# A change to a kernel

A Trainium2 kernel in raw Bass. Each change is traced through the code before it is run; then its result is given, and at the end why.

## The inputs

From the reference program:

~~~python
D_MODEL = 2048
BATCH = 1
SEQ = 256
DEPTH = 1
N_MIXERS = 2
N_HEADS = 16
HEAD_DIM = 128
N_KV_GROUPS = 4
HEADS_PER_GROUP = N_HEADS // N_KV_GROUPS
CMP_BLOCK = 32
CMP_STRIDE = 16
CMP_HIDDEN = 2 * HEAD_DIM
SEL_BLOCK = 64
SEL_TOPK = 16
WINDOW = 512
Q_BLOCK = 128
N_GATES = 3
KV_WIDTH = N_KV_GROUPS * HEAD_DIM
NSA_IN_COLS = N_HEADS * HEAD_DIM + 6 * KV_WIDTH + N_GATES * N_HEADS
REL_BUCKETS = 32
REL_MAX_DIST = 128
SSM_GROUP = 16
SSM_GROUPS = D_MODEL // SSM_GROUP
SSM_STATE = 64
D_FF = ((8 * D_MODEL + 2) // 3 + 255) // 256 * 256
N_NSA_LAYERS = (DEPTH + N_MIXERS - 1) // N_MIXERS
N_S5_LAYERS = DEPTH // N_MIXERS
RMS_EPS = 1e-6
NEG_INF = -1e30
FORCE_SCORE = 1e9
MIX_WIDTH = D_MODEL
BLOCK = 128
EPS = 1e-6
SWA_HEADS = 16
SWA_KV_HEADS = 2
SWA_HEAD_DIM = 64
SWA_GROUP = SWA_HEADS // SWA_KV_HEADS
WINDOW_2 = 128
MLA_HEADS = 8
MLA_Q_RANK = 384
MLA_KV_RANK = 128
MLA_NOPE_DIM = 128
MLA_ROPE_DIM = 64
MLA_V_DIM = 128
MLA_QK_DIM = MLA_NOPE_DIM + MLA_ROPE_DIM
def setup_inputs(seed=0):
    out = dict(first_inputs(seed))
    for name, value in second_inputs(seed + 1).items():
        if name != "x":
            out[name + "_2"] = value
    return out
def setup_inputs(seed=0):
    import zlib
    import numpy as np
    out = dict(_drawn_inputs(seed))
    spreads = {}
    factors = {'mix_norm_g': 7.388,
     'ffn_norm_g': 4.024,
     'final_norm_g': 2.806,
     'cmp_pos_k': 8.0,
     'b_mod_2': 3.729,
     'attn_norm_g_2': 8.0,
     'swa_sinks_2': 45.867,
     'rel_bias_2': 3.033,
     'mla_q_norm_g_2': 8.0,
     'mla_kv_norm_g_2': 8.0,
     'mlp_norm_g_2': 6.159,
     'final_norm_g_2': 7.775}
    for name, (base, spread) in spreads.items():
        noise = np.random.default_rng([zlib.crc32(name.encode()), seed]).standard_normal(out[name].shape)
        drawn = base * np.exp(spread * noise) if base else spread * noise
        out[name] = __import__('jax').numpy.asarray(drawn.astype(out[name].dtype))
    for name, factor in factors.items():
        out[name] = (out[name] * factor).astype(out[name].dtype)
    return out
~~~

## The kernel

This version passes the check below. Parts that the changes do not touch are left out, as marked.

~~~python
import math
from collections import deque
import numpy as np
import concourse.bass as bass
from concourse import mybir
F32 = mybir.dt.float32
F32R = mybir.dt.float32r
ALU = mybir.AluOpType
ACT = mybir.ActivationFunctionType
AX_X = mybir.AxisListType.X
S = 256
D = 2048
KT = D // 128
# ... lines 14 to 16 left out
EPS = 1e-6
NRAW = 4
KB = 1024
# ... lines 20 to 56 left out
CMP = [("c", 0, 0, 0, 256)]
class Plan:
    def __init__(self):
        self.slabs, self.chunks, self.parts, self.order = [], [], [], []
# ... lines 61 to 70 stand in the diff
    def queue(self, *together):
        for i in range(max(len(s["list"]) for s in together)):
            for s in together:
                if i < len(s["list"]):
                    n = len(self.chunks)
                    _, _, nk, last = s["list"][i]
                    self.chunks.append(s["list"][i])
# ... lines 78 to 91 left out
    def uses(self, unit, *banks):
        for b in banks:
            self.bank_turn[unit, b] = self.bank_count[b]
            self.bank_count[b] += 1
    def put(self, *unit):
        self.order.append(unit)
# ... lines 98 to 101 left out
def make_plan():
    P = Plan()
    slab, queue, put = P.slab, P.queue, P.put
    w = "nsa_w_in"
    nsa = {kind: [slab(kind, i, w, 0, KT, c + 256 * i, 256, WIDE, "h1") for i in range(2)]
           for kind, c in (("kc", 2048), ("vc", 2560), ("ks", 3072), ("kw", 4096))}
    nsa["vs"] = slab("vs", 0, w, 0, KT, 3584, 512, TOK512, "h1")
    nsa["gl"] = slab("gl", 0, w, 0, KT, 5040, 128, [("f", 0, 0, 0, S)], "h1")
# ... lines 110 to 116 stand in the diff
    first["list"] = [(first, k, n, k == 12) for k, n in ((0, 2), (2, 2), (4, 4), (8, 4), (12, 4))]
    second["list"] = [(second, k, 4, k == 12) for k in (0, 4, 8, 12)]
# ... lines 119 to 122 left out
    queue(nsa["vs"])
# ... lines 124 to 128 left out
    def down(kind, w, row0, kts, x, pair=False):
# ... lines 130 to 140 left out
    ffn1, P.down1_end = [], []
    for s0, n in ((0, 12), (12, 10)):
# ... lines 143 to 150 left out
        P.down1z_up = len(P.parts)
        ffn1.append((up, down("down1" if s0 == 0 else "down1z", "ffn_w_out", 2 * s0, 2 * n, "hid1")))
        for s in ffn1[-1][1]:
            s["hid0"] = s0
        P.down1_end.append(len(P.parts))
    ffn1_end = len(P.parts)
    W = "w_in_2"
    sl_qa = [slab("qa", i, W, 0, KT, 256 * i, 256, WIDE, "h4", per=4) for i in range(2)]
# ... lines 159 to 171 stand in the diff
           for j in range(4)]
    for s in uq + ukv:
        queue(s)
    out2 = down("out2", "w_out_2", 0, KT, "h5", True)
    out2_end = len(P.parts)
    ffn2, P.down2_end = [], []
# ... lines 178 to 190 left out
    P.chunk_at, P.laid = {}, {}
    for n, (s, k, nk, _) in enumerate(P.chunks):
        P.chunk_at[n] = P.laid.get(s["w"], 0)
        P.laid[s["w"]] = P.chunk_at[n] + 128 * nk * s["nc"]
    P.nsa_end, P.out1_end, P.ffn1_end, P.in2_end, P.out2_end = nsa_end, out1_end, ffn1_end, in2_end, out2_end
# ... lines 196 to 212 left out
    side, later, every = deque(), [], []
# ... lines 214 to 216 left out
    normed = {"h4": 0, "h6": 0}
    flushing = []
    gemvs = deque((p, j) for p in range(6) for j in range(16))
    def unit(*u):
        P.uses(u, *BANKS_OF.get(u[0], ()))
        if u[0] == "ssq":
# ... lines 223 to 229 stand in the diff
        if u[0] == "rowcast":
            have["row"] = u[1]
            if u[1] == 1:
                put("rowkeep", 1)
        if u == ("rstd", 0):
            have["rstd"] = True
# ... lines 236 to 302 left out
        elif x in ("h2", "h3", "h5"):
# ... lines 304 to 314 left out
        which = {"down1z": "h4", "out2": "h6", "down2z": None}[s["kind"]]
# ... lines 316 to 338 left out
        kind, m0 = s["kind"], s["arg"]
# ... lines 340 to 347 left out
        if kind in ("kc", "vc", "ks", "kw", "q"):
# ... lines 349 to 373 left out
    P.part_of = part_of
# ... lines 375 to 379 left out
        s, k, nk, last = P.chunks[n]
# ... lines 381 to 461 left out
    P.split_no, P.put_no = {}, {}
# ... lines 463 to 465 left out
    P.hl_free = hl_free
# ... lines 467 to 543 left out
    st["rate"] = 0.8
# ... lines 545 to 556 stand in the diff
    st["rate"] = 2
# ... lines 558 to 568 left out
    def wait_ge(self, sem, v):
        if v > self.seen.get(sem.num, 0):
            self.seen[sem.num] = v
            self.e.wait_ge(sem, v)
def build(nc, A, out):
    P = make_plan()
    ORDER, SLABS, CHUNKS, PARTS = P.order, P.slabs, P.chunks, P.parts
# ... lines 576 to 579 left out
    for n, (s, k, nk, last) in enumerate(CHUNKS):
        slab_end[s["i"]] = part_end[n]
    at = [BASE]
    def sem(name):
        return nc.alloc_semaphore(name)
    def sb(name, shape, dt=F32, offset=None):
        size = int(np.prod(shape[1:])) * 4
        if offset is None:
            offset = at[0]
            at[0] += (size + 31) // 32 * 32
        return nc.alloc_sbuf_tensor_at("m_" + name, shape, dt, offset=offset)
    ident = sb("ident", [128, 128])
    ones = sb("ones", [128, 128])
# ... lines 593 to 595 left out
    G2c = sb("G2c", [128, 16])
    gates = sb("gates", [128, 3, 16, 4])
    rstd = sb("rstd", [128, S])
    std = sb("std", [128, S])
    w2 = sb("w2", [128, 2, 2, 128])
    hidT = sb("hidT", [128, 2, 2, 60])
# ... lines 602 to 607 stand in the diff
    relb = sb("relb", [33, 16])
    stat = sb("stat", [128, 3, 6, 4])
    cst = sb("cst", [128, 4, 32])
    rstdc = sb("rstdc", [128, 2])
    stdc = sb("stdc", [128, 2])
    rstd2c = sb("rstd2c", [128, 2])
# ... lines 614 to 621 left out
    X = sb("X", [128, 2, D], offset=big_at)
# ... lines 623 to 627 left out
    acc_at = at[0]
# ... lines 629 to 631 left out
    def un(name, shape, kb, dt=F32):
        return sb(name, shape, dt, offset=U + int(kb * KB))
# ... lines 634 to 638 left out
    vs = un("vs", [128, 2, 512], 24)
    vw = un("vw", [128, 2, 512], 28)
# ... lines 641 to 648 left out
    ZHL = [un(f"ZHL{i}", [128, 32, 2, 60], 32 * i, F32R) for i in range(2)]
# ... lines 650 to 661 left out
    SR = [un(f"SR{i}", [128, S], 72 + i) for i in range(2)]
# ... lines 663 to 665 left out
    XG = un("XG", [128, 2, D], 0)
    XGT = un("XGT", [128, KT, S], 16)
    qaT = un("qaT", [128, 8, S], 0)
    Kpad = un("Kpad", [128, 2, 2, S], 8)
# ... lines 670 to 688 stand in the diff
    JUNK2 = sb("JUNK2", [128, 512], offset=acc_at + 6 * KB)
    JUNK3 = un("JUNK3", [128, 512], 20)
    GROW2 = sb("GROW2", [128, D], offset=acc_at)
    region = [nc.alloc_psum_tensor(f"region{i}", [128, 2, 512], F32) for i in range(2)]
    bank = {i: nc.alloc_psum_tensor(f"bank{i}", [128, 512], F32) for i in range(4, 8)}
    ss = bank[6][:, 0:S]
    gate_rows = [nc.dram_tensor(n, [D], F32, kind="Internal").ap() for n in ("gate_out2", "gate_down2")]
    toep = [nc.dram_tensor(n, [16, 384], F32, kind="Internal").ap() for n in ("toepA", "toepB")]
    cols, bmod, posT = consts[:, 0:100], consts[:, 100:196], consts[:, 196:260]
    g_mix, g_ffn, g_fin, g_att2, g_mlp2, g_fin2 = [cols[:, 16 * i:16 * i + 16] for i in range(6)]
    gq, gkv = cols[:, 96:99], cols[:, 99:100]
# ... lines 700 to 703 left out
    l_biasA, l_biasB, l_rope, l_out = sem("l_biasA"), sem("l_biasB"), sem("l_rope"), sem("l_out")
    l_xrows, l_crow = sem("l_xrows"), sem("l_crow")
    l_row = [sem(n) for n in ("l_row_final", "l_row_out2", "l_row_down2", "l_row_final2")]
    l_gate = [sem("l_gate_out2"), sem("l_gate_down2")]
    p_first = sem("p_first")
    p_part, p_ssq, p_toep, p_gates, p_cmpturn = [sem(n) for n in (
        "p_part", "p_ssq", "p_toep", "p_gates", "p_cmpturn")]
    p_kcc, p_vcc, p_cscore, p_cturn, p_scores, p_turn, p_values, p_vrows, p_latent, p_xturn, p_row = [sem(n) for n in (
        "p_kcc", "p_vcc", "p_cscore", "p_cturn", "p_scores", "p_turn", "p_values", "p_vrows", "p_latent", "p_xturn", "p_row")]
    b_out = {b: sem(f"b_out{b}") for b in range(4, 8)}
# ... lines 714 to 727 stand in the diff
    o_step, o_sr, o_zero = sem("o_step"), sem("o_sr"), sem("o_zero")
    free_sem = {0: r_out[0], 1: r_out[1], "x": v_x}
    def halves(s):
        return [region[s["reg"]][:, b, :] for b in range(2)]
    def left(s):
        return region[s["reg"]][:, :, 0:S]
    def right(s):
        return region[s["reg"]][:, :, S:2 * S]
    def by_token(t, n):
        a = t[:, :]
        return bass.AP(tensor=a.tensor, offset=a.offset, ap=[list(a.ap[0]), [0, n], [1, S]])
# ... lines 739 to 744 left out
    def two(b):
        return b[:, :].rearrange("p (m s) -> p m s", m=2)
    def name_slab(kind, arg=0):
        return next(s for s in SLABS if s["kind"] == kind and s["arg"] == arg)
    def freed(kind, arg=0):
        s = name_slab(kind, arg)
        return free_sem[s["free"][0]], s["free"][1]
    def ready(kind, arg=0):
# ... lines 753 to 756 left out
    def filled(unit, b):
        return P.bank_turn[unit, b] + 1
# ... lines 759 to 762 left out
    def tensor_program(e):
# ... lines 764 to 767 left out
        def bank_empty(unit, b):
            w.wait_ge(b_out[b], turn_no(unit, b))
        def tile_of(s, kx):
# ... lines 771 to 788 left out
            elif x in ("h4", "h6"):
                w.wait_ge(a_norm, kx + (1 if x == "h4" else 17))
                w.wait_ge(v_norm, kx + (1 if x == "h4" else 17))
                xh, xl = HI[:, kx, :], LO[:, kx, :]
            elif x in ("hid1", "hid2"):
# ... lines 794 to 799 left out
                else:
# ... lines 801 to 807 stand in the diff
            tiles = [tile_of(s, k + kk) for kk in range(a, z)]
# ... lines 809 to 812 left out
            for i, (xh, _) in enumerate(tiles):
                for _, c, b, off, width in s["groups"]:
                    stop = fin and turn == 1 and i == z - a - 1
                    if pairs:
                        mm = e.matmul(region[s["reg"]][:, b, :], hi[:, i, c:c + 128],
                                      both[:, k + a + i, :, :].rearrange("p a s -> p (a s)"), start=k + a + i == 0, stop=stop,
                                      skip_group_check=True)
                    else:
                        mm = e.matmul(region[s["reg"]][:, b, 0:S], lo[:, i, c:c + 128], xh, start=False, stop=stop,
                                      skip_group_check=True)
            if turn == 1:
                mm.then_inc(p_part, 1)
        def weights(n, kk, half=0):
            s, k, nk, last = CHUNKS[n]
# ... lines 827 to 846 left out
            for g, (kind, c, b, off, width) in enumerate(s["groups"]):
# ... lines 848 to 863 left out
                for i, (wv, xv) in enumerate(((wh, xh), (wh, xl), (wl, xh))):
# ... lines 865 to 871 left out
                    mm = e.matmul(o, lhs, rhs, start=start and i == 0, stop=fin and i == 2, skip_group_check=True)
# ... lines 873 to 877 left out
        def scores(i):
            w.wait_ge(b_out[4], turn_no(("scores", i), 4))
            w.wait_ge(b_out[5], turn_no(("scores", i), 5))
            if i < 16:
# ... lines 882 to 885 left out
                pairs = [lambda blk, n, kT=kT: [(qT[:, i, 128 * blk:128 * blk + 128], kT[:, g, 0:n])] for kT in (ksT, kwT)]
            elif i < 24:
# ... lines 888 to 902 stand in the diff
                    for j, (lhs, rhs) in enumerate(pr):
                        mm = e.matmul(bk[:, o:o + n], lhs, rhs, start=j == 0, stop=j == len(pr) - 1, skip_group_check=True)
            mm.then_inc(p_scores, 1)
# ... lines 906 to 913 left out
        def values(i):
# ... lines 915 to 918 left out
            mm = []
# ... lines 920 to 950 left out
        def rows_turned(which, m0, halves=(0, 1)):
# ... lines 952 to 963 left out
        for name, *arg in ORDER:
# ... lines 965 to 1020 left out
            elif name == "vcc":
                bank_empty(("vcc",), 5)
                for g in range(4):
                    for k in range(2):
                        mm = e.matmul(bank[5][0:15, 128 * g:128 * g + 128], hidT[:, 1, k, 15 * g:15 * g + 15], w2[:, 1, k, :],
                                      start=k == 0, stop=k == 1, skip_group_check=True)
                mm.then_inc(p_vcc, 1)
            elif name == "cscore":
# ... lines 1029 to 1032 left out
                for b in range(2):
                    for i in range(4):
                        n = 15 * (4 * b + i)
                        mm = e.matmul(bank[6][:, n:n + 15], qT[:, 4 * g + i, 128 * b:128 * b + 128], kccT[:, 15 * g:15 * g + 15],
                                      start=n == 0, stop=True, skip_group_check=True)
                mm.then_inc(p_cscore, 1)
            elif name == "cturn":
                g, = arg
                w.wait_ge(v_cp, g + 1)
                bank_empty(("cturn", g), 6)
                e.transpose(bank[6][:, 0:128], Pc[:, 0, :, :], ident[:, :])
                e.transpose(bank[6][:, 128:256], Pc[:, 1, :, :], ident[:, :]).then_inc(p_cturn, 1)
            elif name == "vrows":
                w.wait_ge(*freed("ka"))
                bank_empty(("vrows",), 5)
# ... lines 1048 to 1059 stand in the diff
            return v_gained, m0 // 2 + h + 1
        return v_x, name_slab("out1" if which == "h3" else "out2", m0)["x0"] + h + 1
    def product_no(x, m):
        return (m + 1 if m < 2 else m // 2 + 2) + (9 if x == "h6" else 0)
    def turned_no(which, m0):
        return {"h3": 0, "h4": 4, "h6": 8}[which] + m0 // 4 + 1
# ... lines 1066 to 1092 left out
        n = load_no[what, index]
        return RAW[n % NRAW], l_raw[n % NRAW], 16 * (n // NRAW + 1)
# ... lines 1095 to 1101 stand in the diff
        e.dma_start(consts[:, 0:16], A["columns"][:, 0:16]).then_inc(l_gain, 16)
        e.dma_start(consts[:, 16:260], A["columns"][:, 16:260]).then_inc(l_consts, 16)
        w.wait_ge(v_set, 1)
# ... lines 1105 to 1117 stand in the diff
                return
            w.wait_ge(p_part, slab_end[s["i"]])
            if kind in ("vs", "vw"):
                w.wait_ge(v_rstd, 1)
                dst = vs if kind == "vs" else vw
                if kind == "vs":
                    w.wait_ge(l_table[0], 16)
                e.activation(dst[:, 0, :], reg[0][:, :], ACT.Copy, scale=rstdc[:, 0:1])
                e.activation(dst[:, 1, :], reg[1][:, :], ACT.Copy, scale=rstdc[:, 1:2]).then_inc(out_sem, 1)
# ... lines 1127 to 1144 left out
            elif kind == "glu":
# ... lines 1146 to 1148 left out
                e.activation(quarter_of(HT, h), right(s), ACT.Copy).then_inc(a_right, 1)
            elif kind == "relu":
                h = s["hid"]
                w.wait_ge(p_values, 32)
# ... lines 1153 to 1181 stand in the diff
                i, = arg
                w.wait_ge(l_gain, 16)
                w.wait_ge(l_x[i], 16)
                for m in range(*XTILES[i]):
                    ins = e.activation(HI[:, m, :], xT[:, m, :], ACT.Copy, scale=g_mix[:, m:m + 1])
                ins.then_inc(a_h1, 1)
            elif name == "split":
                u, = arg
                n, a, z = PARTS[u]
                ncol = CHUNKS[n][0]["nc"]
# ... lines 1192 to 1204 left out
            elif name == "square":
# ... lines 1206 to 1209 left out
                e.activation(SQ[j % 2][:, :, :], xT[:, 4 * j:4 * j + 4, :], ACT.Square).then_inc(a_sq, 1)
# ... lines 1211 to 1213 left out
            elif name == "toep":
                w.wait_ge(p_toep, 1)
                e.activation(R16a[:, :], bank[5][0:16, 0:384], ACT.Copy).then_inc(b_out[5], 1)
                e.activation(R16b[:, :], bank[7][0:16, 0:384], ACT.Copy).then_inc(b_out[7], 1)
            elif name == "rstd":
                r, = arg
# ... lines 1220 to 1241 stand in the diff
                for b in range(2):
                    for br in range(3):
                        o = gates[:, br, :, b] if br == 0 else gates[:, 1, :, 2 * (1 - b) + br - 1]
                        src = bank[5][:, 128 * b + 80 + 16 * br:128 * b + 96 + 16 * br]
                        ins = e.activation(o, src, ACT.Sigmoid, scale=rstdc[:, b:b + 1])
# ... lines 1247 to 1253 stand in the diff
                        ins = e.activation(Vpad2[:, kv, par, :, 64 * par:64 * par + 64], src[:, :, 64 * kv:64 * kv + 64], ACT.Copy)
                ins.then_inc(b_out[5], 1)
            elif name == "zsplit":
                kv, = arg
                w.wait_ge(o_z, kv + 1)
                e.activation(ZHL[kv][:, :, 0, :], Z[:, :, :], ACT.Copy).then_inc(a_zhi, 1)
            elif name == "cmpend":
                kv, = arg
                w.wait_ge(p_part, slab_end[f"cmp{kv}"])
                e.activation(ZR[kv][0:120, :], bank[4][0:120, 0:256], ACT.Copy).then_inc(b_out[4], 1)
            elif name == "cmpturn":
                kv, = arg
                w.wait_ge(p_cmpturn, kv + 1)
                e.activation(hidT[:, kv, :, :], block_sums(1), ACT.Copy).then_inc(a_cright, 1)
            elif name == "gelu":
                kv, = arg
# ... lines 1270 to 1381 left out
            elif name == "final":
                m0, = arg
                w.wait_ge(v_rstd, 2)
                for h in range(2):
                    ins = e.activation(X[:, h, 128 * m0:128 * m0 + 512], XG[:, h, 128 * m0:128 * m0 + 512], ACT.Copy,
                                       scale=rstdc[:, h:h + 1])
                ins.then_inc(a_final, 1)
            elif name == "norm":
                x, m = arg
                w.wait_ge(v_ht, product_no(x, m))
                w.wait_ge(p_part, P.ffn1_end if x == "h4" else P.out2_end)
                sh = mod[:, m:m + 1] if x == "h4" else mod[:, 48 + m:49 + m]
                e.activation(HI[:, m, :], HT[m % 8 // 4][:, m % 4, :], ACT.Identity, bias=sh).then_inc(a_norm, 1)
            elif name == "warm":
                e.activation(spare[:, :], epsc[:, :], ACT.Sqrt)
            elif name == "stat4":
                h, = arg
                w.wait_ge(v_stat, 4 + h)
# ... lines 1400 to 1406 stand in the diff
                w.wait_ge(v_store, 3 * h + 2)
                e.dma_start(out_rows[:, h, 512:1024], YROW[:, h, 512:1024]).then_inc(l_out, 16)
    def vector_program(e):
        w = Waits(e)
# ... lines 1411 to 1416 stand in the diff
        def step(ins):
            ins.then_inc(v_step, 1)
# ... lines 1419 to 1435 stand in the diff
            if kind in ("out1", "down1", "down1z"):
                w.wait_ge(l_xrows, 16)
                w.wait_ge(a_sumsq, {"out1": 0, "down1": 8, "down1z": 8}[kind])
                w.wait_ge(p_xturn, {"out1": 0, "down1": 4, "down1z": 4}[kind])
                for h in hs:
                    e.tensor_tensor(X[:, h, c], reg[h][:, :], X[:, h, c], ALU.add).then_inc(v_x, 1)
            else:
# ... lines 1443 to 1446 left out
                else:
                    w.wait_ge(l_row[2], 16)
                    w.wait_ge(a_sumsq, 32)
                    w.wait_ge(p_xturn, 12)
                for h in hs:
                    e.tensor_tensor(GATED[:, h, :], reg[h][:, :], GROW[:, c], ALU.mult).then_inc(v_gmul, 1)
                for h in hs:
                    n_gated[0] += 1
                    w.wait_ge(v_gmul, n_gated[0])
# ... lines 1456 to 1462 stand in the diff
                w.wait_ge(a_right, s["wide"])
            if kind in ("kc", "vc", "ks", "kw", "q"):
                dst = feat_tiles(s)
                e.tensor_tensor(dst, left(s), dst, ALU.add).then_inc(out_sem, 1)
            elif kind == "qa":
                dst = feat_tiles(s)
                e.scalar_tensor_tensor(dst, left(s), 0.125, dst, ALU.mult, ALU.add).then_inc(out_sem, 1)
# ... lines 1470 to 1475 left out
                w.wait_ge(out_sem, s["free"][1])
                w.wait_ge(b_out[6], filled(("rowcast", 1), 6))
                e.tensor_tensor(sa, sa, by_token(rstd, 2), ALU.mult).then_inc(v_scaled, 1)
            elif kind == "glu":
# ... lines 1480 to 1482 left out
                w.wait_ge(out_sem, s["free"][1])
# ... lines 1484 to 1486 left out
                e.tensor_tensor(ht, ht, quarter_of(SA, h), ALU.mult).then_inc(v_hid, 1)
            elif kind == "relu":
                h = s["hid"]
                sa = quarter_of(SA, h)
                e.tensor_tensor(sa, left(s), sa, ALU.add).then_inc(out_sem, 1)
                w.wait_ge(out_sem, s["free"][1])
                w.wait_ge(a_hid, h - 3)
                w.wait_ge(v_hidlo, h - 3)
# ... lines 1495 to 1508 stand in the diff
                i, = arg
# ... lines 1510 to 1516 left out
            elif name == "split":
                u, = arg
                n, a, z = PARTS[u]
                ncol = CHUNKS[n][0]["nc"]
# ... lines 1521 to 1537 left out
            elif name == "feat":
                s = SLABS[arg[0]]
                dst = feat_tiles(s)
                w.wait_ge(r_out[s["reg"]], s["free"][1])
                w.wait_ge(v_rstd, 1)
                e.scalar_tensor_tensor(dst, dst, 128.0 ** -0.5 if s["kind"] == "q" else 1.0, by_token(rstd, 2), ALU.mult,
                                       ALU.mult).then_inc(v_feat, 1)
            elif name == "hid":
# ... lines 1546 to 1550 left out
                e.tensor_tensor(lo, quarter_of(HT, h), hi.bitcast(F32), ALU.subtract).then_inc(v_hidlo, 1)
            elif name == "rstd":
                r, = arg
                w.wait_ge(*sum_read(r))
# ... lines 1555 to 1572 stand in the diff
                raw, landing, value = raw_of("g", (p, j))
# ... lines 1574 to 1576 left out
                e.tensor_tensor_reduce(out=raw[:, :], in0=raw[:, :], in1=CROW[:, :], scale=1.0, scalar=bmod[:, c:c + 1],
                                       op0=ALU.mult, op1=ALU.add, accum_out=mod[:, c:c + 1]).then_inc(v_mod, 1)
            elif name == "zsplit":
                kv, = arg
                w.wait_ge(o_z, kv + 1)
                w.wait_ge(a_zhi, kv + 1)
                e.tensor_tensor(ZHL[kv][:, :, 1, :], Z[:, :, :], ZHL[kv][:, :, 0, :].bitcast(F32), ALU.subtract).then_inc(v_zlo, 1)
            elif name == "cmpturn":
                kv, = arg
# ... lines 1586 to 1636 left out
            elif name == "soft1":
# ... lines 1638 to 1644 left out
                else:
                    w.wait_ge(a_sumsq, 24)
                if i < 16:
                    w.wait_ge(l_biasA, 64)
                elif i < 24:
                    w.wait_ge(l_biasB, 16)
# ... lines 1651 to 1656 stand in the diff
                        table = biasA[:, i, :] if i < 16 else biasB[:, 2 * (i - 16) + br, :]
                        bias = from_right(table, 255, 256) if blk else from_right(table, 127, 128)
                    else:
# ... lines 1660 to 1666 stand in the diff
                w.wait_ge(b_out[4], filled(("scores", i), 4))
                some = slice(0, 4) if i < 24 else slice(0, 3, 2)
                e.tensor_scalar(stt[:, 1, some], stt[:, 0, some], -1.0, None, ALU.mult).then_inc(v_nm, 1)
                if 16 <= i < 24:
                    w.wait_ge(v_nm, i + 1)
                    e.tensor_tensor(stt[:, 4, :], stt[:, 1, :], SK[:, i - 16, :], ALU.add).then_inc(v_sk, 1)
# ... lines 1673 to 1776 left out
            elif name == "norm":
# ... lines 1778 to 1793 left out
                if n:
                    r = 2 if x == "h4" else 3
                    root = by_token(rstd, n)
                    if m < 2:
                        w.wait_ge(p_row, r)
                        root = bank[6][:, 0:S].rearrange("p (m s) -> p m s", m=1)
                    else:
                        w.wait_ge(b_out[6], filled(("rowcast", r), 6))
                    w.wait_ge(b_out[4 + first % 4 // 2], filled(("xturn", x, first // 4 * 4), 4 + first % 4 // 2))
                    if first >= 8:
                        w.wait_ge(a_norm, base + first - 6)
                        w.wait_ge(v_norm, base + first - 6)
                    e.tensor_tensor(HT[first % 8 // 4][:, first % 4:first % 4 + n, :], XGT[:, first:first + n, :], root,
                                    ALU.mult).then_inc(v_ht, 1)
                if m > 0 and m != 2:
                    low(m - 1)
                if m == KT - 1:
# ... lines 1811 to 1817 stand in the diff
                    e.tensor_scalar(y, y, rstdc[:, h:h + 1], None, ALU.mult).then_inc(v_store, 1)
    def gpsimd_program(e):
# ... lines 1820 to 1838 left out
        for name, *arg in ORDER:
# ... lines 1840 to 1881 left out
            elif name == "gate":
                p, = arg
                w.wait_ge(v_mod, 16 * p + 16)
                dst = gate_rows[p // 3]
# ... lines 1886 to 1901 left out
            elif name == "qrzero":
                w.wait_ge(v_ht, product_no("h4", 15))
                e.dma_start(cosT[:, :], A["c_cos"]).then_inc(l_rope, 16)
                e.dma_start(causal[:, :], A["c_causal"]).then_inc(l_rope, 16)
                e.dma_start(sinT[:, :], A["c_sin"]).then_inc(l_rope, 16)
# ... lines 1907 to 1916 stand in the diff
        w = Waits(e)
        for n, (what, index) in enumerate(P.loads):
# ... lines 1919 to 1929 left out
            if what == "w":
                s, k, nk, _ = CHUNKS[index]
                cells = nk * s["nc"]
                src, dst = chunk_of(A[s["w"]], P.chunk_at[index], cells), raw[:, 0:cells]
            else:
                p, j = index
                src, dst = A["w_mod_2"][16 * p + j], raw[:, :]
# ... lines 1937 to 1964 left out
def lay_out(inputs):
    arrays = {n: np.ascontiguousarray(inputs[n]) for n in IN_NAMES}
    P = make_plan()
    for name in P.laid:
        w = arrays[name][0]
# ... lines 1970 to 1976 stand in the diff
    arrays["x_rows"] = np.ascontiguousarray(arrays["x"][0].reshape(2, 128, D).transpose(1, 0, 2))
    arrays["x"] = np.ascontiguousarray(arrays["x"][0].T.reshape(KT, 128, S).transpose(1, 0, 2))
# ... lines 1979 to 1987 left out
def kernel(**inputs):
# ... lines 1989 to 1993 left out
    A = {}
    for name, a in arrays.items():
        A[name] = nc.dram_tensor(f"in_{name}", a.shape, F32, kind="ExternalInput").ap()
# ... lines 1997 to 2000 left out
~~~

## The check

Each version is built for the chip and then run in the instruction-level simulator with its race detector on. The run must end, and the outputs must be finite and agree with the reference within bounds. A version can fail by a data race, a semaphore race, a deadlock, NaN or inf, wrong values, a read of memory that it has not written, or a refusal by the build. The simulator fills memory that was never written with NaN and refuses most reads of bytes that still belong to an earlier tile.

## Change 1, to the kernel above

~~~diff
--- before.py
+++ after.py
@@ -61,10 +61,10 @@
         self.loads = []
         self.bank_turn = {}
         self.bank_count = {b: 0 for b in range(4, 8)}
-    def slab(self, kind, arg, w, row0, kts, c0, ncol, groups, x, per=None, base=0):
+    def slab(self, kind, arg, w, row0, kts, c0, ncol, groups, x, per=None, base=0, cols=None):
         per = per or max(1, min(8, 2048 // ncol))
         s = dict(tail={("down1z", 12): 1, ("out2", 12): 1, ("down2z", 12): 2}.get((kind, arg), 0), i=len(self.slabs), kind=kind, arg=arg, w=w, row0=row0, kts=kts, c0=c0, nc=ncol,
-                 groups=groups, x=x, base=base, reg=len(self.slabs) % 2)
+                 groups=groups, x=x, base=base, cols=cols or slice(c0, c0 + ncol), reg=len(self.slabs) % 2)
         s["list"] = [(s, k, min(per, kts - k), k + per >= kts) for k in range(0, kts, per)]
         self.slabs.append(s)
         return s
@@ -110,7 +110,7 @@
     nsa["vw"] = slab("vw", 0, w, 0, KT, 4608, 512, TOK512, "h1")
     nsa["q"] = [slab("q", i, w, 0, KT, 256 * i, 256, WIDE, "h1") for i in range(8)]
     cmps = [dict(i=f"cmp{kv}", kind="cmp", arg=kv, w=("cmp_w1_k", "cmp_w1_v")[kv], row0=0, kts=32, c0=0, nc=256,
-                 groups=CMP, x="z", tail=0) for kv in range(2)]
+                 groups=CMP, x="z", tail=0, cols=slice(0, 256)) for kv in range(2)]
     for s in cmps:
         s["list"] = [(s, k, 8, k == 24) for k in range(0, 32, 8)]
     first, second = nsa["kc"]
@@ -159,13 +159,19 @@
     sl_ka = slab("ka", 0, W, 0, KT, 1024, 256, [("f", 0, 0, 0, S), ("f", 128, 0, 256, S)], "h4")
     sl_qa += [slab("qa", i, W, 0, KT, 256 * i, 256, WIDE, "h4") for i in range(2, 4)]
     sl_cq = slab("cq", 0, W, 0, KT, 1280, 384, [("f", 0, 0, 0, S), ("f", 128, 0, 256, S), ("f", 256, 1, 0, S)], "h4", per=4)
-    sl_ckv = slab("ckv", 0, W, 0, KT, 1664, 192, [("f", 0, 0, 0, S), ("f", 64, 0, 256, S)], "h4")
+    sl_ckv = slab("ckv", 0, W, 0, KT, 1664, 256, [("f", 0, 0, 0, S), ("f", 128, 1, 0, S)], "h4",
+                  cols=[*range(1664, 1856), *range(1824, 1856), *range(1792, 1824)])
     queue(sl_qa[0], sl_qa[1])
     for s in (sl_ka, sl_qa[2], sl_qa[3], sl_cq, sl_ckv):
         queue(s)
     in2_end = len(P.parts)
-    uq = [slab("uq", j, "w_uq_2", 0, 3, 384 * j, 384,
-               [("f", 0, 0, 0, S), ("f", 192, 0, 256, S), ("f", 64, 1, 0, S), ("f", 256, 1, 256, S)], "cq", per=3)
+    def uq_columns(j):
+        nope = [192 * h + c for h in (2 * j, 2 * j + 1) for c in range(128)]
+        rope = [192 * h + 128 + c for h in (2 * j, 2 * j + 1) for c in range(64)]
+        return nope + rope + [c ^ 32 for c in rope]
+    uq = [slab("uq", j, "w_uq_2", 0, 3, 0, 512,
+               [("f", 0, 0, 0, S), ("f", 128, 0, 256, S), ("f", 256, 1, 0, S), ("f", 384, 1, 256, S)], "cq", per=3,
+               cols=uq_columns(j))
           for j in range(4)]
     ukv = [slab("ukv", j, "w_ukv_2", 0, 1, 512 * j, 512,
                 [("f", 0, 0, 0, S), ("f", 256, 0, 256, S), ("v0", 0, 1, 0, 256), ("v1", 0, 1, 256, 256)], "ckv", per=1)
@@ -223,7 +229,7 @@
             if u[1] == 0:
                 P.uses(("sum", 0), 6)
         elif u[0] == "latent":
-            P.uses(("sum", 3 + u[1]), 6)
+            P.uses(("sum", 3), 6)
         put(*u)
         if u[0] == "xturn" and u[1] == "h3":
             have["h3"] = u[2] + 4
@@ -545,12 +551,9 @@
     attention(16, 0, 8, False, "h5")
     run(*sl_qa[2:4])
     run(sl_cq)
-    put("latsq", 0)
-    later.append(("latent", 0))
     run(sl_ckv)
     flush("h5")
-    put("latsq", 1)
-    later.append(("latent", 1))
+    later.append(("latent",))
     run(*uq)
     drain()
     run(*ukv)
@@ -602,6 +605,9 @@
     kccT = sb("kccT", [128, 60])
     epsc = sb("epsc", [128, 1])
     eps2c = sb("eps2c", [128, 1])
+    eps192c = sb("eps192c", [128, 1])
+    stdl = sb("stdl", [128, 4])
+    rstdl = sb("rstdl", [128, 4])
     sinkr = sb("sinkr", [128, 16])
     SK = sb("SK", [128, 8, 4])
     rela = sb("rela", [33, 16])
@@ -670,19 +676,18 @@
     Vpad2 = un("Vpad2", [128, 2, 2, 2, 128], 12)
     CQH = un("CQH", [128, 4, S], 16, F32R)
     CQL = un("CQL", [128, 4, S], 20, F32R)
-    krp = un("krp", [128, S], 24)
     SP2 = [un(f"SP2_{i}", [128, 768], 64 + 3 * i) for i in range(3)]
     PT2 = [un("PT2_0", [128, 2, 384], 73), un("PT2_1", [128, 2, 384], 25)]
-    ropeX, ropeT, ropeU = [sb(n, [128, 2, S], offset=acc_at + 2 * KB * i) for i, n in enumerate(("ropeX", "ropeT", "ropeU"))]
+    ropeT, ropeU = [sb(n, [128, S], offset=acc_at + KB * i) for i, n in enumerate(("ropeT", "ropeU"))]
     vT2 = un("vT2", [128, S], 31)
     causal = un("causal", [128, S], 28)
     cosT = un("cosT", [128, S], 29)
     sinT = un("sinT", [128, S], 30)
     biasB = un("biasB", [128, 16, S], 32)
-    CQ = un("CQ", [128, 4, S], 48)
     CSQ = un("CSQ", [128, 4, S], 52)
     qnT = un("qnT", [128, 8, S], 48)
-    qrT = un("qrT", [128, 8, S], 56)
+    qrT = un("qrT", [128, 4, S], 56)
+    KRpad = un("KRpad", [128, 2, S], 60)
     knT = un("knT", [128, 8, S], 32)
     vb = un("vb", [128, 2, 1024], 40)
     YROW = un("YROW", [128, 2, D], 48)
@@ -714,14 +719,14 @@
     r_out = [sem("r_out0"), sem("r_out1")]
     a_h1, a_hi, a_right, a_cact, a_cexp, a_exp, a_hsplit, a_h3, a_silu, a_hid = [sem(n) for n in (
         "a_h1", "a_hi", "a_right", "a_cact", "a_cexp", "a_exp", "a_hsplit", "a_h3", "a_silu", "a_hid")]
-    a_std, a_norm, a_sumsq, a_final, a_latsq, a_lathi, a_rope, a_kv, a_q, a_put, a_store = [sem(n) for n in (
-        "a_std", "a_norm", "a_sumsq", "a_final", "a_latsq", "a_lathi", "a_rope", "a_kv", "a_q", "a_put", "a_store")]
+    a_std, a_norm, a_sumsq, a_final, a_lat, a_vb, a_q, a_put, a_store = [sem(n) for n in (
+        "a_std", "a_norm", "a_sumsq", "a_final", "a_lat", "a_vb", "a_q", "a_put", "a_store")]
     v_set, v_h1, v_feat, v_scaled, v_lo, v_x, v_mod, v_rstd, v_vzero, v_pc0, v_cmp, v_cp = [sem(n) for n in (
         "v_set", "v_h1", "v_feat", "v_scaled", "v_lo", "v_x", "v_mod", "v_rstd", "v_vzero", "v_pc0", "v_cmp", "v_cp")]
     v_nm, v_sk, v_step, v_p, v_hsplit, v_h3, v_hid, v_hidlo, v_ht, v_norm, v_gained, v_stat, v_spread = [sem(n) for n in (
         "v_nm", "v_sk", "v_step", "v_p", "v_hsplit", "v_h3", "v_hid", "v_hidlo", "v_ht", "v_norm", "v_gained", "v_stat", "v_spread")]
-    v_gates, v_sinks, v_lat, v_latlo, v_rope, v_ropeout, v_gmul, v_yg, v_store = [sem(n) for n in (
-        "v_gates", "v_sinks", "v_lat", "v_latlo", "v_rope", "v_ropeout", "v_gmul", "v_yg", "v_store")]
+    v_gates, v_sinks, v_latlo, v_rope, v_gmul, v_yg, v_store = [sem(n) for n in (
+        "v_gates", "v_sinks", "v_latlo", "v_rope", "v_gmul", "v_yg", "v_store")]
     a_zhi, a_cright, a_gelu, v_zlo = [sem(n) for n in ("a_zhi", "a_cright", "a_gelu", "v_zlo")]
     o_z = sem("o_z")
     a_sq = sem("a_sq")
@@ -801,7 +806,10 @@
                     xh, xl = HXH[:, kx - 16, :], HXL[:, kx - 16, :]
             else:
                 m = kx if x == "cq" else 3
-                w.wait_ge(v_latlo, 1 if x == "cq" else 2)
+                if x == "cq":
+                    w.wait_ge(*freed("cq"))
+                else:
+                    w.wait_ge(v_latlo, 1)
                 xh, xl = CQH[:, m, :], CQL[:, m, :]
             return xh, xl
         def half_of_part(s, u, a, z, k, turn, fin):
@@ -888,15 +896,14 @@
                 h = i - 16
                 w.wait_ge(*freed("qa", h // 2))
                 w.wait_ge(*freed("ka"))
-                w.wait_ge(o_zero, 3)
+                w.wait_ge(o_zero, 2)
                 pairs = [lambda blk, n, par=par: [(qaT[:, h, 128 * blk:128 * blk + 128], Kpad[:, h // 4, par, 0:n])] for par in range(2)]
             else:
                 h = i - 24
-                w.wait_ge(o_zero, 4)
                 w.wait_ge(v_rope, 2 + h // 2)
                 w.wait_ge(*freed("ukv", h // 2))
                 pairs = [lambda blk, n: [(qnT[:, h, 128 * blk:128 * blk + 128], knT[:, h, 0:n]),
-                                         (qrT[:, h, 128 * blk:128 * blk + 128], krp[:, 0:n])]]
+                                         (qrT[:, h // 2, 128 * blk:128 * blk + 128], KRpad[:, h % 2, 0:n])]]
             for br, pair in enumerate(pairs):
                 for blk, bk, o, n in ((0, bank[4], 128 * br, 128), (1, bank[5], 256 * br, 256)):
                     pr = pair(blk, n)
@@ -1048,12 +1055,14 @@
                 e.transpose(bank[5][:, 0:128], vT2[:, 0:128], ident[:, :])
                 e.transpose(bank[5][:, 128:256], vT2[:, 128:256], ident[:, :]).then_inc(p_vrows, 1)
             elif name == "latent":
-                i, = arg
-                ms = ((0, 1, 2), (3,))[i]
-                w.wait_ge(a_latsq, i + 1)
-                bank_empty(("sum", 3 + i), 6)
-                for j, m in enumerate(ms):
-                    mm = e.matmul(ss, ones[:, :], CSQ[:, m, :], start=j == 0, stop=j == len(ms) - 1, skip_group_check=True)
+                w.wait_ge(a_lat, 3)
+                bank_empty(("sum", 3), 6)
+                e.matmul(ss, ones[:, :], CSQ[:, 3, :], start=True, stop=True, skip_group_check=True)
+                for c, ms in ((S, (0, 1, 2)), (S + 2, (3,))):
+                    for h in range(2):
+                        for m in ms:
+                            mm = e.matmul(bank[6][:, c + h:c + h + 1], CSQ[:, m, 128 * h:128 * h + 128], ones[:, 0:1],
+                                          start=False, stop=m == ms[-1], skip_group_check=True)
                 mm.then_inc(p_latent, 1)
     def quarter(which, m0, h):
         if which == "h4":
@@ -1095,7 +1104,6 @@
     load_no = {x: n for n, x in enumerate(P.loads)}
     def sum_read(r):
         return b_out[6], filled(("sum", r), 6)
-    roots = {("rstd", 0): 1, ("latent", 0): 3, ("latent", 1): 4}
     out_rows = out[0].rearrange("(t p) d -> p t d", p=128)
     def scalar_program(e):
         w = Waits(e)
@@ -1105,13 +1113,6 @@
         e.activation(spare[:, :], ones[:, 0:1], ACT.Square)
         def root(dst, src, n):
             return e.activation(dst, src, ACT.Sqrt, bias=epsc[:, 0:1], scale=1.0 / n)
-        def rope_swap(c, src, n):
-            w.wait_ge(v_rope, c)
-            for q in (2, 3):
-                p = q ^ 1
-                ins = e.activation(ropeX[32 * q:32 * q + 32, 0:n, :],
-                                   src[32 * p:32 * p + 32, :].rearrange("p (h s) -> p h s", h=n), ACT.Copy)
-            ins.then_inc(a_rope, 1)
         def evac(s):
             kind, reg, out_sem = s["kind"], halves(s), r_out[s["reg"]]
             if kind[:3] in ("out", "dow"):
@@ -1153,29 +1154,33 @@
                 w.wait_ge(v_hid, h - 3)
                 e.activation(quarter_of(SA, h), right(s), ACT.Copy).then_inc(a_right, 1)
             elif kind == "ka":
-                w.wait_ge(o_zero, 3)
+                w.wait_ge(o_zero, 2)
                 for kv in range(2):
                     for par in range(2):
                         e.activation(Kpad[64 * par:64 * par + 64, kv, par, :], reg[0][64 * kv:64 * kv + 64, 0:S], ACT.Copy)
                 e.activation(vT2[:, :], reg[0][:, S:2 * S], ACT.Copy).then_inc(out_sem, 1)
             elif kind == "cq":
-                e.activation(CQ[:, 0, :], reg[0][:, 0:S], ACT.Copy)
-                e.activation(CQ[:, 1, :], reg[0][:, S:2 * S], ACT.Copy)
-                e.activation(CQ[:, 2, :], reg[1][:, 0:S], ACT.Copy).then_inc(out_sem, 1)
+                for m in range(2):
+                    e.activation(CQH[:, m, :], reg[0][:, S * m:S * m + S], ACT.Copy, scale=gq[:, m:m + 1])
+                e.activation(CSQ[:, 0:2, :], two(reg[0]), ACT.Square).then_inc(a_lat, 1)
+                e.activation(CQH[:, 2, :], reg[1][:, 0:S], ACT.Copy, scale=gq[:, 2:3])
+                e.activation(CSQ[:, 2, :], reg[1][:, 0:S], ACT.Square).then_inc(a_lat, 1)
             elif kind == "ckv":
-                e.activation(CQ[:, 3, :], reg[0][:, 0:S], ACT.Copy).then_inc(a_kv, 1)
-                rope_swap(0, reg[0][:, S:2 * S], 1)
+                e.activation(CQH[:, 3, :], reg[0][:, 0:S], ACT.Copy, scale=gkv[:, 0:1])
+                e.activation(CSQ[:, 3, :], reg[0][:, 0:S], ACT.Square).then_inc(a_lat, 1)
             elif kind == "uq":
                 j = s["arg"]
-                w.wait_ge(v_latlo, 2)
+                if j >= 2:
+                    w.wait_ge(p_latent, 1)
                 e.activation(qnT[:, 2 * j:2 * j + 2, :], two(reg[0]), ACT.Copy).then_inc(a_q, 1)
-                rope_swap(1 + j, reg[1][:, :], 2)
             elif kind == "ukv":
                 j = s["arg"]
                 w.wait_ge(b_out[4], filled(("scores", 23), 4))
-                e.activation(knT[:, 2 * j:2 * j + 2, :], two(reg[0]), ACT.Copy)
-                e.activation(vb[:, :, 256 * j:256 * j + 256], reg[1][:, :].rearrange("p (t c) -> p t c", t=2),
-                             ACT.Copy).then_inc(out_sem, 1)
+                w.wait_ge(v_rstd, 3)
+                for t in range(2):
+                    ins = e.activation(vb[:, t, 256 * j:256 * j + 256], reg[1][:, 256 * t:256 * t + 256], ACT.Copy,
+                                       scale=rstdl[:, 2 + t:3 + t])
+                ins.then_inc(a_vb, 1)
         for u in ORDER:
             name, *arg = u
             if name == "h1":
@@ -1220,22 +1225,12 @@
                 w.wait_ge(p_ssq, 4)
                 root(std[:, :], ss, D)
                 root(stdc[:, :], bank[6][:, S:S + 2], D).then_inc(b_out[6], 1)
-            elif name == "latsq":
-                i, = arg
-                a, b = ((0, 3), (3, 4))[i]
-                if i == 0:
-                    w.wait_ge(*freed("cq"))
-                else:
-                    w.wait_ge(a_kv, 1)
-                e.activation(CSQ[:, a:b, :], CQ[:, a:b, :], ACT.Square).then_inc(a_latsq, 1)
             elif name == "latent":
-                i, = arg
-                a, b = ((0, 3), (3, 4))[i]
-                w.wait_ge(p_latent, i + 1)
-                w.wait_ge(v_rstd, roots[u] - 1)
-                root(std[:, :], ss, (384, 128)[i]).then_inc(b_out[6], 1)
-                w.wait_ge(v_lat, i + 1)
-                e.activation(CQH[:, a:b, :], CQ[:, a:b, :], ACT.Copy).then_inc(a_lathi, 1)
+                w.wait_ge(p_latent, 1)
+                w.wait_ge(v_rstd, 2)
+                root(std[:, :], ss, 128)
+                e.activation(stdl[:, 0:2], bank[6][:, S:S + 2], ACT.Sqrt, bias=eps192c[:, 0:1], scale=192.0 / 384)
+                root(stdl[:, 2:4], bank[6][:, S + 2:S + 4], 128).then_inc(b_out[6], 1)
             elif name == "gates":
                 w.wait_ge(p_gates, 1)
                 w.wait_ge(v_rstd, 1)
@@ -1247,7 +1242,7 @@
                 ins.then_inc(b_out[5], 1)
             elif name == "vrows":
                 w.wait_ge(p_vrows, 1)
-                w.wait_ge(o_zero, 3)
+                w.wait_ge(o_zero, 2)
                 src = bank[5][:, 0:256].rearrange("p (h c) -> p h c", h=2)
                 for kv in range(2):
                     for par in range(2):
@@ -1400,7 +1395,7 @@
                 root(stdc[:, h:h + 1], total[:, 0, h:h + 1], D).then_inc(a_std, 1)
             elif name == "store":
                 h, = arg
-                w.wait_ge(v_rstd, 5 + h)
+                w.wait_ge(v_rstd, 4 + h)
                 y = YROW[:, h, 1536:2048]
                 w.wait_ge(v_yg, 7 + h)
                 e.activation(y, y, ACT.Copy, scale=rstdc[:, h:h + 1]).then_inc(a_store, 1)
@@ -1411,6 +1406,7 @@
         e.memset(ones[:, :], 1.0).then_inc(v_set, 1)
         e.memset(eps2c[:, :], EPS * EPS).then_inc(v_set, 1)
         e.memset(epsc[:, :], EPS).then_inc(v_set, 1)
+        e.memset(eps192c[:, :], 192 * EPS)
         e.memset(rela[32:33, :], NEG).then_inc(v_set, 1)
         e.memset(relb[32:33, :], NEG).then_inc(v_set, 1)
         n_step, n_gated = [0], [0]
@@ -1419,17 +1415,6 @@
             n_step[0] += 1
         def stepped():
             w.wait_ge(v_step, n_step[0])
-        def rope_rest(c, src, n, dst, out_sem):
-            w.wait_ge(a_rope, c + 1)
-            w.wait_ge(l_rope, 48)
-            for h in range(n):
-                ins = e.tensor_tensor(ropeT[64:128, h, :], src[64:128, S * h:S * h + S], cosT[64:128, :], ALU.mult)
-                if h == n - 1:
-                    ins.then_inc(out_sem, 1)
-                ins = e.tensor_tensor(ropeU[64:128, h, :], ropeX[64:128, h, :], sinT[64:128, :], ALU.mult)
-            ins.then_inc(v_ropeout, 1)
-            w.wait_ge(v_ropeout, c + 1)
-            e.tensor_tensor(dst, ropeT[64:128, 0:n, :], ropeU[64:128, 0:n, :], ALU.add).then_inc(v_rope, 1)
         def add_rows(s, hs):
             kind, reg = s["kind"], halves(s)
             c = slice(128 * s["arg"], 128 * s["arg"] + 512)
@@ -1456,7 +1441,7 @@
                     e.tensor_tensor(X[:, h, c], GATED[:, h, :], X[:, h, c], ALU.add).then_inc(v_x, 1)
         def evac(s):
             kind, reg, out_sem = s["kind"], halves(s), r_out[s["reg"]]
-            if kind in ("vs", "vw", "gl", "ka", "cq", "ukv"):
+            if kind in ("vs", "vw", "gl", "ka"):
                 return
             w.wait_ge(p_part, slab_end[s["i"]])
             if s["groups"] is WIDE:
@@ -1495,14 +1480,39 @@
                 w.wait_ge(a_norm, 32)
                 w.wait_ge(v_norm, 32)
                 e.scalar_tensor_tensor(quarter_of(HT, h), sa, 0.0, sa, ALU.max, ALU.mult).then_inc(v_hid, 1)
+            elif kind == "cq":
+                for m in range(3):
+                    w.wait_ge(a_lat, m // 2 + 1)
+                    ins = e.scalar_tensor_tensor(CQL[:, m, :], reg[m // 2][:, S * (m % 2):S * (m % 2) + S], gq[:, m:m + 1],
+                                                 CQH[:, m, :].bitcast(F32), ALU.mult, ALU.subtract)
+                ins.then_inc(out_sem, 1)
+            elif kind == "ukv":
+                j = s["arg"]
+                w.wait_ge(b_out[4], filled(("scores", 23), 4))
+                w.wait_ge(v_rstd, 3)
+                w.wait_ge(a_vb, j + 1)
+                e.tensor_tensor(knT[:, 2 * j:2 * j + 2, :], two(reg[0]), by_token(rstd, 2), ALU.mult).then_inc(out_sem, 1)
             elif kind == "ckv":
+                w.wait_ge(a_lat, 3)
+                e.scalar_tensor_tensor(CQL[:, 3, :], reg[0][:, 0:S], gkv[:, 0:1], CQH[:, 3, :].bitcast(F32),
+                                       ALU.mult, ALU.subtract).then_inc(v_latlo, 1)
+                w.wait_ge(l_rope, 48)
                 w.wait_ge(o_zero, 3)
-                rope_rest(0, reg[0][:, S:2 * S], 1, krp[64:128, :].rearrange("p (h s) -> p h s", h=1), out_sem)
+                e.tensor_tensor(ropeT[0:64, :], reg[1][0:64, 0:S], cosT[0:64, :], ALU.mult)
+                e.tensor_tensor(ropeU[0:64, :], reg[1][64:128, 0:S], sinT[64:128, :], ALU.mult).then_inc(out_sem, 1)
+                w.wait_ge(out_sem, s["free"][1])
+                e.tensor_tensor(KRpad[0:64, 0, :], ropeT[0:64, :], ropeU[0:64, :], ALU.add)
+                e.tensor_tensor(KRpad[64:128, 1, :], ropeT[0:64, :], ropeU[0:64, :], ALU.add).then_inc(v_rope, 1)
             elif kind == "uq":
                 j = s["arg"]
-                w.wait_ge(o_zero, 4)
+                w.wait_ge(l_rope, 48)
+                w.wait_ge(a_norm, 16)
+                w.wait_ge(v_norm, 16)
+                e.tensor_tensor(ropeT[:, :], reg[1][:, 0:S], cosT[:, :], ALU.mult)
                 w.wait_ge(a_q, j + 1)
-                rope_rest(1 + j, reg[1][:, :], 2, qrT[64:128, 2 * j:2 * j + 2, :], out_sem)
+                e.tensor_tensor(ropeU[:, :], reg[1][:, S:2 * S], sinT[:, :], ALU.mult).then_inc(out_sem, 1)
+                w.wait_ge(out_sem, s["free"][1])
+                e.tensor_tensor(qrT[:, j, :], ropeT[:, :], ropeU[:, :], ALU.add).then_inc(v_rope, 1)
         for u in ORDER:
             name, *arg = u
             if name == "h1":
@@ -1555,18 +1565,9 @@
                 e.reciprocal(rstdc[:, :], stdc[:, :])
                 e.reciprocal(rstd[:, :], std[:, :]).then_inc(v_rstd, 1)
             elif name == "latent":
-                i, = arg
-                ms, gcols = (((0, 1, 2), gq), ((3,), gkv))[i]
-                w.wait_ge(*sum_read(3 + i))
+                w.wait_ge(*sum_read(3))
+                e.reciprocal(rstdl[:, :], stdl[:, :])
                 e.reciprocal(rstd[:, :], std[:, :]).then_inc(v_rstd, 1)
-                w.wait_ge(v_rstd, roots[u])
-                for j, m in enumerate(ms):
-                    ins = e.scalar_tensor_tensor(CQ[:, m, :], CQ[:, m, :], gcols[:, j:j + 1], rstd[:, :], ALU.mult, ALU.mult)
-                ins.then_inc(v_lat, 1)
-                a, b = ms[0], ms[-1] + 1
-                w.wait_ge(v_lat, i + 1)
-                w.wait_ge(a_lathi, i + 1)
-                e.tensor_tensor(CQL[:, a:b, :], CQ[:, a:b, :], CQH[:, a:b, :].bitcast(F32), ALU.subtract).then_inc(v_latlo, 1)
             elif name == "gemv":
                 p, j = arg
                 c = 16 * p + j
@@ -1651,6 +1652,7 @@
                     w.wait_ge(v_sinks, 1)
                 else:
                     w.wait_ge(l_rope, 48)
+                    w.wait_ge(v_rstd, 3)
                 for j, o, n, br, blk in softmax_parts(i):
                     src = bank[5][:, 256 * br:256 * br + 256] if blk else bank[4][:, 128 * br:128 * br + 128]
                     if i < 24:
@@ -1660,7 +1662,7 @@
                         bias = causal[:, :] if blk else causal[:, 128:256]
                     ins = e.tensor_tensor_reduce(
                         out=sp[:, o:o + n], in0=src, in1=bias,
-                        scale=1.0 if i < 24 else 192.0 ** -0.5, scalar=SK[:, i - 16, j:j + 1] if 16 <= i < 24 else -3.0e38,
+                        scale=1.0 if i < 24 else rstdl[:, blk:blk + 1], scalar=SK[:, i - 16, j:j + 1] if 16 <= i < 24 else -3.0e38,
                         op0=ALU.add, op1=ALU.max, accum_out=stt[:, 0, j:j + 1])
                     if br == (1 if i < 24 else 0):
                         ins.then_inc(b_out[5 if blk else 4], 1)
@@ -1811,7 +1813,7 @@
                     low(m)
             elif name == "store":
                 h, = arg
-                w.wait_ge(v_rstd, 5 + h)
+                w.wait_ge(v_rstd, 4 + h)
                 for m0 in (0, 4, 8):
                     y = YROW[:, h, 128 * m0:128 * m0 + 512]
                     w.wait_ge(v_yg, m0 // 2 + h + 1)
@@ -1907,10 +1909,9 @@
                 w.wait_ge(a_final, 4)
                 e.memset(Kpad[:, :, :, :], 0.0).then_inc(o_zero, 1)
                 e.memset(Vpad2[:, :, :, :, :], 0.0).then_inc(o_zero, 1)
-                e.memset(krp[0:64, :], 0.0).then_inc(o_zero, 1)
                 w.wait_ge(a_norm, 16)
                 w.wait_ge(v_norm, 16)
-                e.memset(qrT[0:64, :, :], 0.0).then_inc(o_zero, 1)
+                e.memset(KRpad[:, :, :], 0.0).then_inc(o_zero, 1)
     def chunk_of(t, first, cells):
         return bass.AP(tensor=t.tensor, offset=t.offset + first, ap=[[cells, 128], [1, cells]])
     def sync_program(e):
@@ -1970,7 +1971,7 @@
         flat = np.empty(P.laid[name], np.float32)
         for n, (s, k, nk, _) in enumerate(P.chunks):
             if s["w"] == name:
-                rows = w[(s["row0"] + k) * 128:(s["row0"] + k + nk) * 128, s["c0"]:s["c0"] + s["nc"]]
+                rows = w[(s["row0"] + k) * 128:(s["row0"] + k + nk) * 128, s["cols"]]
                 at = P.chunk_at[n]
                 flat[at:at + rows.size].reshape(128, nk, s["nc"])[:] = rows.reshape(nk, 128, s["nc"]).transpose(1, 0, 2)
         arrays[name] = flat
~~~

### Trace

1. Inventory in diff order.
- `slab` and `cmps` gain `cols`.
- `ckv` becomes 256 columns over both banks. `uq` becomes 512 columns, permuted.
- The two latent units become one, `("latent",)`, using bank 6 once. Both `latsq` units go.
- New tiles: `eps192c`, `stdl`, `rstdl`, `KRpad`. `ropeT`/`ropeU` shrink and `qrT` halves. `ropeX`, `krp` and `CQ` go.
- Semaphores `a_lat` and `a_vb` arrive; several latent and rope semaphores go.
- Tensor: new waits for `cq`/`ckv` operands, the rope pair in `scores`, and extra columns in `latent`.
- Scalar: evacuations of `cq`, `ckv`, `uq`, `ukv`, and one root unit; `store` waits on 4+h.
- Vector: evacuations of the same four slabs, the `rstdl` reciprocal, the softmax scale, and `store` 4+h.
- Gpsimd: one zeroing fewer. Host: rows are taken by `s["cols"]`.

2. Column lists. `ckv` has 192 + 32 + 32 = 256 entries. Positions 128..191 hold rope columns 1792..1855, and 192..255 hold 1824..1855 then 1792..1823, the half swap. Group `("f", 128, 1, 0, S)` puts rope on partitions 0:64 of bank 1 and the swap on 64:128. For `uq`, j=0 gives 256 nope, 128 rope and 128 swapped columns, 512 in all. `c ^ 32` stays inside a head because 192h+128 is a multiple of 64. j=3 covers heads 6 and 7, ending at column 1535 before the permutation. A chunk holds 3·512 = 1536 cells, below the 2048 used by others; `ckv` holds 8·256 = 2048. Layout and slab agree.

3. Are the rope tables right at the new rows? The old code read `cosT[64:128]` and `sinT[64:128]` only; the new one also reads rows 0:64. The DMA fills all of `cosT[:, :]` and `sinT[:, :]`, so no byte is unwritten. How `c_cos` and `c_sin` are built is left out, so whether their halves repeat cannot be seen.

4. `cq` evacuation. Scalar writes `CQH` 0 and 1 and squares bank 0, `a_lat` 1; then bank 1, `a_lat` 2. Vector waits `m // 2 + 1`, so 1, 1, 2. While Vector reads bank 0, Scalar is in bank 1, so no bank collision. `out_sem` rises once after m=2, as the old single increment did. Tensor's `freed("cq")` therefore covers both `CQH` and `CQL`.

5. `ckv`. Scalar writes `CQH[3]` and `CSQ[3]`, `a_lat` 3. Vector waits 3, writes `CQL[3]`, `v_latlo` 1, which is what the `ukv` matmuls await. `ropeU[0:64]` takes PSUM 64:128 and `sinT[64:128]`; only one input is SBUF. The two adds read `ropeT[0:64]` and `ropeU[0:64]`, the same starting quadrant, so the Trainium skill's VectorE rule on two SBUF inputs is met. Same-engine read-after-write needs a semaphore: `w.wait_ge(out_sem, s["free"][1])` supplies it, raised by the later of the two products on a FIFO engine.

6. `KRpad` occupies 60..62 KB and `qrT` 56..60 KB. Zeroing waits `a_norm` and `v_norm` 16 and makes `o_zero` 3. Counts: Kpad 1, Vpad2 2, KRpad 3. `ka`, `vrows` and scores 16..23 now wait 2; `ckv` waits 3. Rows 64:128 of slot 0 and 0:64 of slot 1 stay zero. `qrT[:, j]` has head 2j below and 2j+1 above, so `h // 2` with `KRpad[:, h % 2]` picks the right half. The removed wait on `o_zero` 4 protected zero rows that `qrT` no longer has.

7. `uq`. Scalar reads bank 0 (`a_q` j+1) while Vector's first product reads bank 1. The increment of `out_sem` follows `wait_ge(a_q, j + 1)`, so the region is not freed early. `qnT` pair j=2 starts at 48+4 = 52 KB, on top of `CSQ` (52..56). `if j >= 2: w.wait_ge(p_latent, 1)` closes it. Pairs 0 and 1 use 48..52, formerly `CQ`. For j=0, v_rope becomes 2; j=3 makes 5; `scores` waits 2 + h//2, a match.

8. Can the `p_latent` wait lock? Tensor reaches `latent` at the latest by `drain()` before `ukv`, if `drain` empties `later` (its body is left out). uq slabs 2 and 3 take regions released by earlier slabs, so Tensor can likely get there. `latent` needs `a_lat` 3, raised before any uq evacuation. No cycle shows.

9. Latent matmuls. `ss` starts with `start=True`, clearing the bank's bits. Columns S, S+1 then take three `start=False` matmuls each: the first overwrites, two add. S+2 and S+3 take one. An output of 260 columns fits a bank. Scalar's root of columns S:S+2 is sqrt(sum·192/384 + 192·eps), i.e. sqrt(192)·rms, so `rstdl` carries the old 192^-0.5. Partition is the query token within block h, and the softmax uses `rstdl[:, blk:blk + 1]`, correct. Using a causal mask of zero or huge negative, a positive scale on either order of add and multiply does no harm.

10. Is that scale legal as a pointer? The Trainium skill says a VectorE scalar operand may be an immediate or a `[P, 1]` operand. Whether this builder's `scale` takes one is not printed; `gemv` passes a pointer only as `scalar`. This remains a risk.

11. `ukv`. K needs rstd along the free axis: `by_token(rstd, 2)`; V needs it per partition: `rstdl[:, 2 + t:3 + t]`. Both wait `v_rstd` 3. Vector waits `b_out[4]` for scores 23, which Vector itself raises in soft1; `drain()` precedes `run(*ukv)`, so program order allows it if attention is drained there. Scalar reads bank 1, Vector bank 0 after `a_vb`; `out_sem` rises after both. Values can rely on it.

12. `v_rstd`: the `rstd` unit 1, `stat` 2, latent 3, `stat4` 4 and 5. Both `store` waits say 4 + h, in agreement. `std` is rewritten after `v_rstd` 2. `eps192c` has no increment of its own but precedes the `rela` increment on the FIFO engine, and Scalar reads it after `v_rstd` 2, much later. `stdl` is written before the `b_out[6]` increment that Vector awaits.

13. `ropeT`/`ropeU` at `acc_at`..+2 KB lie inside the former 6 KB. `CQH` and `CQL` overlay `XGT`, whose h4 reads end before the h4 matmuls can. `JUNK3` at 20 KB also overlaps `CQL`; its user is left out. Small tiles add 96 bytes; the total cannot be formed.

14. Weighing: no printed line gives a fault. The riskiest new access is `qnT` over `CSQ`, closed by `w.wait_ge(p_latent, 1)`. Residual doubt sits in the rope tables' rows 0:64 and the pointer `scale`. The forecast is a pass.

Verdict before the run: it passes the check (chance of passing: 74 in 100).

### Result

The version failed with a data race.

~~~text
RaceCondition: Single-core race (core 0)
WRITE(m_ropeT_148) without proper synchronization with prior op READ(m_ropeT_148) which is DVE instruction #1369, but this WRITE is only synchronized with DVE instructions through #1367.
Prior Instruction I-19018 : DVE TensorTensor out=[dt.float32@m_KRpad_158_set+33024:[[512, 64], [1, 256]]] in=[dt.float32@m_ropeT_148_set:[[256, 64], [1, 256]], dt.float32@m_ropeU_149_set:[[256, 64], [1, 256]]] op=AluOpType.add  update:S[v_rope]++1
Current Instruction I-19036 : DVE TensorTensor wait:S[v_norm]>=16 out=[dt.float32@m_ropeT_148_set:[[256, 128], [1, 256]]] in=[dt.float32@region0_set+512:[[1024, 128], [1, 256]], dt.float32@m_cosT_152_set:[[256, 128], [1, 256]]] op=AluOpType.mult 
~~~

## Trying a fix

The current instruction is the first product of a `uq` slab, writing `ropeT[:, :]`. The prior one, DVE #1369, is the second add of `ckv`, which reads `ropeT[0:64]` and raises `v_rope`. Vector is known finished only through #1367: this fits the `ropeU` product, whose `out_sem` increment `ckv` awaits, with the two adds as #1368 and #1369. Nothing in `uq` awaits `v_rope`. The removed `rope_swap` on Scalar did, and `rope_rest` waited for its `a_rope`; the replacement products dropped that chain. The same slip stands between each `uq` slab and the next, for `ropeT` and `ropeU`. `ckv` leaves `v_rope` at 1 and each slab adds 1, so slab j must await j + 1 before its first product; one wait there covers all four slabs and both tiles.

~~~diff
--- before.py
+++ after.py
@@ -1509,4 +1509,5 @@
                 w.wait_ge(a_norm, 16)
                 w.wait_ge(v_norm, 16)
+                w.wait_ge(v_rope, j + 1)
                 e.tensor_tensor(ropeT[:, :], reg[1][:, 0:S], cosT[:, :], ALU.mult)
                 w.wait_ge(a_q, j + 1)
~~~

Slab j now starts its products only after the last add that reads `ropeT` and `ropeU`: the `ckv` adds for j = 0, slab j - 1 afterwards. Those adds precede the wait in Vector's own program, so the wait cannot lock, and no count or tile size changes. What remains is a later fault hidden by this one: the reuse of `qnT`, `knT` and the `acc_at` region, the scale pointer's arithmetic, or rope table rows 0:64. A pass is more likely. Chance of passing: 77 in 100.

The patched version passed the check.

The run confirms that one wait removes the reported race and that no other fault shows in the simulator; the patched version was not run on a chip. The patch cures the fault: each `uq` product now starts after the add that last read the scratch tiles. The change stands whole. The message reports only the step from `ckv` to the first `uq` slab; that each `uq` slab races with the next is read from the printed `uq` branch alone, and waits in units that are left out may cover some of those steps.

## Why change 1 failed

The checker's rule, shown by the message, is that program order on Vector alone does not order a read and a later write of the same bytes. A semaphore raised by the reader, or by something ordered after it, has to be awaited before the write, or an explicit drain has to stand between the two.

Before the change the cover went through Scalar: `rope_swap` waited on `v_rope` c and raised `a_rope`, and `rope_rest` waited on `a_rope` c + 1. The Trainium skill's measured same-engine case is the opposite order, a stale read after a write, so harm on a chip is unclear here.

The trace in hindsight. The forecast of a pass was wrong. Step 7 went through `uq` and counted `v_rope` for `scores` only ("For j=0, v_rope becomes 2; j=3 makes 5"). It never asked who last read `ropeT` before the first product. Step 5 applied the semaphore rule only to the read of `ropeT` after its write, inside `ckv`. Step 13 checked where the scratch tiles lie, not that five slabs reuse them.

Step 14's "no printed line gives a fault" was false: the diff deletes the waits of `rope_swap` and `rope_rest` in full view. Step 1 mentioned that rope semaphores go, but no step listed the waits lost with them.

Step 10's doubt about the pointer `scale` did not materialise: both versions were built with it, and the patched version agrees with the reference in the simulator. The rope table rows 0:64 of step 3 are likewise used in the patched version.

To carry over. When a change removes waits, list them and, for every tile that is written again, find the wait that orders the last read before that write, directly or through another engine, including where Vector does both.
